# A change to a kernel

A Trainium2 kernel in raw Bass. Each change is traced through the code before it is run; then its result is given, and at the end why.

## The inputs

From the reference program:

~~~python
D_MODEL = 1024
BATCH = 1
SEQ = 256
DEPTH = 2
HEAD_DIM = 64
MIX_HALF = D_MODEL // 2
SGU_GROUPS = 4
SGU_WIDTH = MIX_HALF
SGU_GROUP_DIM = SGU_WIDTH // SGU_GROUPS
CHUNK = 128
DIFF_HEADS = MIX_HALF // (2 * HEAD_DIM)
DIFF_QK = DIFF_HEADS * 2 * HEAD_DIM
DIFF_V = DIFF_HEADS * 2 * HEAD_DIM
Q_BLOCK = 128
DIL_PAIRS = ((128, 1), (512, 4), (2048, 16))
DIL_GROUPS = len(DIL_PAIRS)
DIL_HEADS = MIX_HALF // HEAD_DIM
DIL_WIDTH = DIL_HEADS * HEAD_DIM
WIN_BLOCK = 128
CONV_WIDTH = MIX_HALF
CONV_K = 31
EVEN_IN = 2 * SGU_WIDTH + 2 * DIFF_QK + DIFF_V
ODD_IN = 2 * DIL_GROUPS * DIL_WIDTH + DIL_WIDTH + 2 * CONV_WIDTH
MIX_OUT = SGU_WIDTH + DIFF_V
N_EVEN = (DEPTH + 1) // 2
N_ODD = DEPTH // 2
N_EXPERTS = 16
N_EXPERT_GROUPS = 4
EXPERTS_PER_GROUP = N_EXPERTS // N_EXPERT_GROUPS
TOP_K = 2
EXPERT_FF = D_MODEL // 2
RMS_EPS = 1e-6
LN_EPS = 1e-5
kernel_name = 'hybrid_sgu_diffattn_dilated_conformer_moe'
~~~

The reference program's inputs, by name, type and shape:

~~~text
x: float32 [1, 256, 1024]
c: float32 [1, 1024]
norm1_g: float32 [2, 1024]
norm2_g: float32 [2, 1024]
ada_w: float32 [2, 1024, 6144]
ada_b: float32 [2, 6144]
ev_w_in: float32 [1, 1024, 2560]
ev_w_out: float32 [1, 1024, 1024]
sgu_ln_g: float32 [1, 512]
sgu_ln_b: float32 [1, 512]
sgu_w: float32 [1, 4, 128, 128]
sgu_b: float32 [1, 4, 128]
lam_q1: float32 [1, 64]
lam_k1: float32 [1, 64]
lam_q2: float32 [1, 64]
lam_k2: float32 [1, 64]
diff_subln_g: float32 [1, 128]
od_w_in: float32 [1, 1024, 4608]
od_w_out: float32 [1, 1024, 1024]
conv_w: float32 [1, 31, 512]
conv_b: float32 [1, 512]
conv_ln_g: float32 [1, 512]
conv_ln_b: float32 [1, 512]
router_w: float32 [1024, 16]
router_b: float32 [16]
moe_w_gu: float32 [2, 16, 1024, 1024]
moe_w_down: float32 [2, 16, 512, 1024]
final_g: float32 [1024]
~~~

## The kernel

This version passes the check below. Parts that the changes do not touch are left out, as marked.

~~~python
from contextlib import ExitStack
import concourse.bass as bass
from concourse import mybir
ALU = mybir.AluOpType
ACT = mybir.ActivationFunctionType
AX = mybir.AxisListType.X
F32 = mybir.dt.float32
F32R = mybir.dt.float32r
I32 = mybir.dt.int32
P = 128
D = 1024
KC = D // P
T = 2
PANELS = 7
POS = 16
SLOTS = 64
W = 512
BIG = 1e34
# ... lines 19 to 21 left out
C_C, C_NG, C_ADAB, C_CONVB, C_CLG, C_CLB = 0, 8, 40, 136, 140, 144
C_CONVW = 148
C_SGUB = C_CONVW + 4 * TAPS
C_RW = C_SGUB + 4
C_ALL = C_RW + KC * 16
# ... lines 27 to 34 stand in the diff
FIRST, SECOND = 4, 5
RANKS = [0, 1, 12, 2, 3, 6, 7, 8, 9, 10, 11, 4, 5]
# ... lines 37 to 88 left out
def t_at(l, *use):
    return l * len(T_USES) + T_USES.index(use) + 1
FIRST_ADA = [0, 2, 1, 3]
PRE = [[("ada", 0), ("ada", 2), ("in", "v"), ("in", "q"), ("ada", 1), ("ada", 3), ("ada", 4), ("ada", 5), ("in", "k"),
# ... lines 93 to 99 stand in the diff
BODY_AT = [PRE_AT[0] + len(PRE[0]), PRE_AT[1] + len(PRE[1])]
class Place:
    def __init__(self, at):
        self.slot = at % PANELS
        self.before = at // PANELS
        self.landed = 16 * (self.before + 1)
# ... lines 106 to 113 stand in the diff
class Turn:
# ... lines 115 to 120 left out
NORM_ROOT = [1, 6, 7, 9, 10]
# ... lines 122 to 128 stand in the diff
        h0 = 4 * j if t == 0 else 2 * (j - 2)
        return t, slice(h0, h0 + nh), nh, nk
    h0 = j if t == 0 else 4 * ((j - 2) // 2) + (j - 2) % 2
    return t, slice(h0, h0 + 2 * nh - 1, 2), nh, nk
def heads_of(s):
    return list(range(s.start, s.stop, s.step or 1))
def trunk(nc, x, cols, rows, router_b, ada_w, ev_w_in, ev_w_out, sgu_w, od_w_in, od_w_out, w_gu, w_down,
          final_g, out):
    ctx = ExitStack()
    with ctx:
        def sb(name, shape, dt=F32):
            return ctx.enter_context(nc.sbuf_tensor(name, shape, dt))
        def sem(name):
            return ctx.enter_context(nc.semaphore(name))
# ... lines 143 to 149 left out
        col = sb("col", [P, C_ALL])
# ... lines 151 to 153 left out
        dist = sb("dist", [P, 4, 2 * P])
        slot_no = dist[:, 0, 0:P]
        small = sb("small", [P, 896])
        flag = sb("flag", [P, 2], I32)
        HEAD, TAIL = 7168, 5632
# ... lines 159 to 166 left out
        with nc.sbuf_tensor("tail", [P, TAIL], F32) as tail:
            pass
        bank = [ctx.enter_context(nc.psum_tensor(f"bank{b}", [P, 512], F32)) for b in range(8)]
        mixT = xh[:, :, :].rearrange("p t (a n) -> p (t a) n", n=2 * P)
        def panel(s):
            return ring[:, s, :].rearrange("p (c n) -> p c n", c=KC)
        def view(off, *dims, base=scr):
            n = 1
            for d in dims:
                n *= d
            if base is scr and off >= HEAD:
                base, off = tail, off - HEAD
            v = base[:, off:off + n]
            if len(dims) == 2:
                v = v.rearrange("p (a b) -> p a b", a=dims[0])
            if len(dims) == 3:
                v = v.rearrange("p (a b c) -> p a b c", a=dims[0], b=dims[1])
            if len(dims) == 4:
                v = v.rearrange("p (a b c d) -> p a b c d", a=dims[0], b=dims[1], c=dims[2])
            return v
        sm = lambda off, *dims: view(off, *dims, base=small)
# ... lines 188 to 190 left out
        scale = lambda l, s, c: mod[:, l, 24 * s + 8 + c:24 * s + 9 + c]
# ... lines 192 to 197 left out
        nslope = sm(80, 2, 8)
        qscale = sm(96, 4)
        lamrow = sm(100, 8)
        lam_t = sm(108, 4)
        mx = sm(112, 2, 8)
        nm_ev = sm(128, 2, 8)
        den_ev = sm(144, 2, 8)
# ... lines 205 to 212 stand in the diff
        mv = sm(412, 4)
# ... lines 214 to 233 left out
        qT = [view(0, 4, 256), view(1024, 4, 256)]
        kT = [view(2048, 4, 256), view(3072, 4, 256)]
        vv = view(4096, 2, 512)
        idx = view(7168, 256).bitcast(I32)
# ... lines 238 to 245 left out
        acc_odd = [gb[:, 0, 0:W], gb[:, 0, W:2 * W]]
        acc_experts = acc_odd + [gb[:, 1, W:2 * W], view(512, W)]
        ROW_BANK = [bank[b] for b in (4, 5, 7, 4, 4, 5)]
        def acc_of(j):
            return (acc_even if j // 2 % 2 == 0 else acc_odd)[j % 2]
        sg = gb[:, 1, :].rearrange("p (c n) -> p c n", c=4)
        glu = view(5120, 4, 286)
# ... lines 253 to 259 stand in the diff
        pcur = [slots[:, k] for k in range(2)]
        pg = [view(512 * k, 2, 2 * P) for k in range(2)]
        pt = [view(1024 + 512 * k, 2, 2 * P) for k in range(2)]
# ... lines 263 to 288 left out
        panel_done = [sem(f"panel_done{s}") for s in range(PANELS)]
# ... lines 290 to 292 left out
        const_step, consts, dist_i, dist_done, sguw_masked = (sem(n) for n in (
            "const_step", "consts", "dist_i", "dist_done", "sguw_masked"))
# ... lines 295 to 299 left out
        quarter, xh_dve = sem("quarter"), sem("xh_dve")
        part_ready, acc_ready, half_ready = (sem(n) for n in ("part_ready", "acc_ready", "half_ready"))
        ada_step = sem("ada_step")
        dve_step = sem("dve_step")
# ... lines 304 to 306 left out
        turn_full, turn_free = sem("turn_full"), sem("turn_free")
        misc_full, misc_free = sem("misc_full"), sem("misc_free")
        fill_act = [sem("fill_act0"), sem("fill_act1")]
        fill_dve = [sem("fill_dve0"), sem("fill_dve1")]
        score_done, score_out, p_ready, a_ready, lam_part = (sem(n) for n in (
# ... lines 312 to 314 left out
            "vn_ready", "sgu_mixed", "aout_ready", "bout_ready"))
# ... lines 316 to 321 stand in the diff
        ov_in = [sem(f"over_in{l}") for l in range(2)]
# ... lines 323 to 349 left out
        def split(l, b):
            return (BLOCKS - 1) * l + b + 1
        def nth(l, b):
            return BLOCKS * l + b + 1
        FILLS = [[("in", n, h) for n, _ in EV_ORDER for h in range(2)] + [("out", j, t) for j in range(2) for t in range(2)],
                 [("in", n, h) for n, _ in OD_ORDER for h in range(2)] + [("out", j, t) for j in range(2) for t in range(2)]]
        DVE_EMPTIES = [{0, 1}, {"a", 0, 1}]
        def emptied(l, f):
            mine = FILLS[l][f][1] in DVE_EMPTIES[l]
            n = sum((FILLS[l][g][1] in DVE_EMPTIES[l]) == mine for g in range(f + 1))
            return (fill_dve if mine else fill_act)[l], n
        def wait_fill(eng, l, f):
            pl = pre_place(l, FILLS[l][f][:2])
            eng.wait_ge(panel_done[pl.slot], pl.done)
        def fill_bank(f, l=1):
            return bank[f % 4] if l else bank[4 + f] if f < 2 else bank[(f - 2) % 4]
        block = ctx.enter_context(nc.Block())
        @block.sync
        def _(sp):
# ... lines 369 to 372 left out
            def load_pre(l):
                offs = dict(EV_ORDER if l == 0 else OD_ORDER)
                for k, (kind, n) in enumerate(PRE[l]):
# ... lines 376 to 380 left out
                    else:
                        src = out_v[l][:, :, n * W:(n + 1) * W]
                    load(pl, panel(pl.slot), src, PRE_AT[l] + k >= PANELS)
                    if l == 0 and k == 4:
                        sp.dma_start(sgw, sgu_w[0].rearrange("g t s -> t g s")).then_inc(sguw_in, 16)
                    if l == 0 and k == 5:
                        sp.dma_start(row, rows.partition_broadcast(P)).then_inc(rows_in, 16)
                        sp.dma_start(rb_row[:, :], router_b.partition_broadcast(P)).then_inc(rb_in, 16)
            def load_front(l, n, expert):
                src = gu_v[l][1, expert]
                for c in range(4):
                    sp.dma_start(front[n][c], src[:, c * D:(c + 1) * D]).then_inc(front_in[n], 16)
            def load_body(l):
                e = {k: k for k in range(NATURAL)}
                for at, (kind, k) in enumerate(BODY[l]):
# ... lines 396 to 401 stand in the diff
                        load_front(l, 1, 1)
                    if (kind, k) == ("D", NATURAL):
                        sp.wait_ge(front_done, 3 * l + 2)
# ... lines 405 to 409 left out
                    if k not in e:
                        if k == NATURAL:
                            sp.wait_ge(order_ready, l + 1)
# ... lines 413 to 510 left out
        def _(pe):
# ... lines 512 to 519 left out
            def transposes(blocks, which=None, rows_=P):
                which = which or turn
                b = bank[6] if which is turn else bank[7]
                take(which)
                for k, src in enumerate(blocks):
                    ins = pe.transpose(b[:, k * P:(k + 1) * P], src, ident[:, :])
                give(which, ins)
# ... lines 527 to 562 left out
            def ada_sum(acc, pl):
                take(misc)
                pe.wait_ge(panel_done[pl.slot], pl.done)
                ins = column_sums(bank[7], 0, acc, ones[:, 0:1])
                give(misc, ins)
# ... lines 568 to 613 left out
            def gate_rows(l, s, halves=(0, 1)):
                for h in halves:
                    take(misc)
                    for m in range(4):
                        c = 24 * s + 16 + 4 * h + m
                        ins = pe.matmul(bank[7][:, m * P:(m + 1) * P], mod[:, l, c:c + 1].to_broadcast([P, P]),
                                        ident[:, :], start=True, stop=True)
                    give(misc, ins)
            def fill(l, f, part=None):
# ... lines 623 to 639 left out
                for c in range(first_c, first_c + (4 if part is None else 2)):
# ... lines 641 to 649 left out
                    for h in range(2):
# ... lines 651 to 653 left out
                        else:
                            for m in range(2):
                                ins = pe.matmul(banks[h][:, m * 256:(m + 1) * 256],
                                                w[:, c, (2 * h + m) * P:(2 * h + m + 1) * P], x_part[:, c, :],
                                                start=(c == 0 and m == 0), stop=(c == KC - 1), skip_group_check=True)
# ... lines 659 to 665 stand in the diff
                for step in ATT_PE[l]:
                    if step == "F":
# ... lines 668 to 673 left out
                    t, hs, nh, nk = att_fill(l, j)
                    if step[0] == "S" and l == 0:
                        if n >= 2:
                            pe.wait_ge(score_out, n)
# ... lines 678 to 702 left out
                    else:
                        if j in (0, 2):
                            take(misc)
                            if l == 0 and j == 0:
                                pe.wait_ge(*emptied(0, 7))
                        pe.wait_ge(turn_free, at_turn[n])
# ... lines 709 to 712 left out
                        for v, h in enumerate(heads):
                            for kb in range(nb):
                                for o in range(0, P, r):
                                    a = (v * nb + kb) * P + o
                                    ins = pe.matmul(bank[7][o:o + r, h * wd:(h + 1) * wd], p_[n % 2][:, a:a + r],
                                                    vv[:, kb, h * wd:(h + 1) * wd], start=(kb == 0), stop=(kb == nb - 1),
                                                    skip_group_check=True)
                        if j in (1, 5):
                            give(misc, ins)
# ... lines 722 to 727 stand in the diff
                def late_rows(*js):
                    for j in js:
                        row_products(bank[j // 2 % 2], pre_place(0, ("ada", j)))
                def late_sums():
# ... lines 732 to 736 left out
                    pe.wait_ge(panel_done[pl.slot], pl.done)
                    give(misc, column_sums(bank[7], 8, acc_of(10), ones[:, 0:1]))
                def spatial():
                    pe.wait_ge(score_out, 6)
# ... lines 741 to 781 left out
            def odd():
# ... lines 783 to 796 left out
                def conv_squares():
                    take(misc)
                    pe.wait_ge(sq_ready, 1)
                    for t in range(T):
                        for c in range(4):
                            ins = pe.matmul(bank[7][:, t:t + 1], sg[:, c, t * P:(t + 1) * P], ones[:, 0:1],
                                            start=(c == 0), stop=(c == 3))
                    give(misc, ins)
                def conv_rows():
                    take(misc)
# ... lines 807 to 828 stand in the diff
                    ins = pe.matmul(bank[6][g:g + 32, 0:2 * P], col[:, o:o + 32], hT[:, c, :], start=(c < 4), stop=(c >= 4),
                                    skip_group_check=True)
# ... lines 831 to 1065 left out
        def _(act):
            turn = Turn()
            def turn_copy(dst, n):
                act.wait_ge(turn_full, turn.value(1))
                turn.tick()
                act.activation(dst, n, ACT.Copy).then_inc(turn_free, 1)
            def square(ph, k):
                t, j = (k % 2, k // 2) if ph % 2 else (k // 2, k % 2)
                to = view(2048 + W * k, W) if ph % 2 else xh[:, t, j * W:(j + 1) * W]
                of = xs[:, t, j * W:(j + 1) * W] if ph in (0, 1, 3) else bank[4 + k][:, :]
                return act.activation(to, of, ACT.Square, accum_out=ssq4[:, t, j:j + 1])
# ... lines 1077 to 1085 stand in the diff
                for k in (0, 1, 3):
                    act.wait_ge(tail_full, 4 * l + k + 1)
# ... lines 1088 to 1091 left out
            def norm(ph):
                act.wait_ge(pow_done, NORM_ROOT[ph])
                for j in range(2):
                    of = bank[4 + j][:, :] if ph == 2 else xs[:, 0, j * W:(j + 1) * W]
                    act.activation(xh[:, 0, j * W:(j + 1) * W], of, ACT.Copy, scale=rstd[:, 0:1]).then_inc(xh_ready, 1)
# ... lines 1097 to 1107 left out
                if s == 1:
# ... lines 1109 to 1111 left out
                    act.activation(router_sum, bank[6][:, 0:2 * P], ACT.Copy).then_inc(router_out, 1)
# ... lines 1113 to 1115 left out
            def exps(l, n, j, s_, nm, den):
                t, hs, nh, nk = att_fill(l, j)
                act.wait_ge(score_out, n + 1)
                for v, h in enumerate(heads_of(hs)):
                    slope = 2.0 ** (-2 * (h // 2 + 1)) if l == 0 else 2.0 ** -(h + 1)
                    o = s_[n % 2][:, v * nk:(v + 1) * nk]
# ... lines 1122 to 1128 stand in the diff
                    j = int(step[1]) if len(step) > 1 else 0
                    n, t = base + j, att_fill(l, j)[0]
                    if step == "F":
                        if todo:
                            for f in todo.pop(0):
                                f()
                    elif step[0] == "S":
                        if l == 0:
                            exps(l, n, j, s_, nm_ev[:, t, :], den_ev[:, t, :])
                        else:
                            exps(l, n, j, s_, nm_od[:, g, 8 * t:8 * t + 8], den_od[:, g, 8 * t:8 * t + 8])
                    elif step[0] == "T":
                        w = 2 * P if l == 0 else 4 * P
                        turn_copy(p_[n % 2][:, 0:w], bank[6][:, 0:w])
            def even():
# ... lines 1144 to 1173 left out
                def u_out(h):
                    wait_fill(act, 0, 8 + h)
                    act.activation(uu[:, h, :], fill_bank(8 + h, 0)[:, :], ACT.Gelu_apprx_tanh).then_inc(fill_act[0], 1)
# ... lines 1177 to 1182 left out
            def empty_odd(f):
                _, name, h = FILLS[1][f]
                wait_fill(act, 1, f)
                b = fill_bank(f)
                if name == "gate":
# ... lines 1188 to 1221 stand in the diff
                l, a = ROUTE_ROWS[n]
                pl = body_place(l, ("A", a))
                act.wait_ge(panel_done[pl.slot], pl.done)
                act.activation(acc_experts[n % 4], ROW_BANK[n][:, :], ACT.Copy).then_inc(acc_out, 1)
            def route(l):
                act.wait_ge(lgm_ready, l + 1)
                act.activation(pr, lg, ACT.Exp).then_inc(pr_ready, 1)
# ... lines 1229 to 1310 left out
        def _(dve):
            misc = Turn()
            steps = [0]
            def step(ins):
                steps[0] += 1
                ins.then_inc(dve_step, 1)
                dve.wait_ge(dve_step, steps[0])
            def misc_in():
                dve.wait_ge(misc_full, misc.value(1))
                misc.tick()
# ... lines 1321 to 1338 left out
            def ada_out(l, j):
                misc_in()
                ada_add(l, j, bank[7]).then_inc(misc_free, 1)
# ... lines 1342 to 1344 left out
            def gates_out(s, halves=(0, 1)):
                for h in halves:
                    misc_in()
                    dve.tensor_copy(gb[:, s, h * W:(h + 1) * W], bank[7][:, :]).then_inc(misc_free, 1)
            ada = lambda j: ada_acc(acc_of(j), pre_place(0, ("ada", j)))
            def late_ada_out():
                misc_in()
                bias = col[:, C_ADAB:C_ADAB + 96].rearrange("p (l k) -> p l k", l=2)
                dve.tensor_tensor(mod[:, 0, 32:48], bank[7][:, 0:16], bias[:, 0, 32:48], ALU.add).then_inc(misc_free, 1)
            def scale_up(l, s, cs):
                o = C_NG + 8 * (2 * l + s)
                dve.wait_ge(misc_free, misc.n)
# ... lines 1357 to 1359 left out
            def open_phase(ph):
# ... lines 1361 to 1373 stand in the diff
            def tail_rstd(ph):
# ... lines 1375 to 1416 left out
            def scores(l, n, j, s_, nm, d):
# ... lines 1418 to 1433 left out
                dve.tensor_tensor(nm[:, hs], m, nslope[:, l, hs], ALU.mult).then_inc(score_out, 1)
            def at_turn_of(l, n):
# ... lines 1436 to 1441 stand in the diff
                r = rden[:, t, hs]
                step(dve.reciprocal(r, den_ev[:, t, hs]))
# ... lines 1444 to 1451 left out
            def sub_norm(t):
                misc_in()
                dve.tensor_copy(oo, bank[7][:, :]).then_inc(misc_free, 1)
                dve.wait_ge(misc_free, misc.n)
# ... lines 1456 to 1459 left out
            def sub_norm_scale(t):
# ... lines 1461 to 1464 left out
                dve.scalar_tensor_tensor(out=b4, in0=o4, scalar=1.0 - LAM_INIT,
                                         in1=row[:, R_SUBG:R_SUBG + P].unsqueeze(1).to_broadcast([P, 4, P]),
# ... lines 1467 to 1480 stand in the diff
                    o = R_LAM + 128 * k
                    step(dve.tensor_tensor(lam_p[:, k, :], row[:, o:o + 64], row[:, o + 64:o + 128], ALU.mult))
                dve.tensor_reduce(lam_t[:, 0:2], lam_p, AX, ALU.add).then_inc(lam_part, 1)
# ... lines 1484 to 1542 left out
            def odd():
# ... lines 1544 to 1558 left out
                def taps(js):
                    for j in js:
                        for c in range(4):
                            src = glu[:, c, j:j + 256]
                            w = col[:, C_CONVW + c * TAPS + j:C_CONVW + c * TAPS + j + 1]
                            if j == 0:
                                ins = dve.tensor_scalar(conv[:, c, :], src, w, col[:, C_CONVB + c:C_CONVB + c + 1],
                                                        ALU.mult, ALU.add)
                            else:
                                dve.wait_ge(conv_step, n_conv[0] - 3)
                                ins = dve.scalar_tensor_tensor(out=conv[:, c, :], in0=src, scalar=w, in1=conv[:, c, :],
                                                               op0=ALU.mult, op1=ALU.add)
                            n_conv[0] += 1
                            if n_conv[0] < 4 * TAPS:
# ... lines 1573 to 1609 stand in the diff
                       .then_inc(misc_free, 1)
                    dve.wait_ge(misc_free, misc.n)
                    dve.tensor_copy(stat[:, 1:2], mv[:, 0:1]).then_inc(pow_asked, 1)
                    dve.wait_ge(pow_done, 8)
                    for t in range(T):
                        ins = dve.tensor_scalar(sg[:, 0, t * P:(t + 1) * P], ident[:, :], mv[:, 2 + t:3 + t], None, ALU.mult)
                    ins.then_inc(diag_ready, 1)
                def conv_norm():
                    misc_in()
                    dve.tensor_tensor(conv, bank[7][:, 0:256].unsqueeze(1).to_broadcast([P, 4, 256]), conv, ALU.mult)\
# ... lines 1620 to 1652 stand in the diff
                for t in range(T):
                    ins = dve.scalar_tensor_tensor(out=tmp[:, t, :], in0=vals[:, t, :], scalar=one[:, t:t + 1],
# ... lines 1655 to 1768 left out
                def activation(b):
                    dve.wait_ge(sil_ready, nth(l, b))
                    dve.tensor_tensor(act_t[b % 2], bank[b % 2][:, 256:512], sil[b % 2], ALU.mult).then_inc(act_ready, 1)
# ... lines 1772 to 1941 left out
~~~

## The check

Each version is built for the chip and then run in the instruction-level simulator with its race detector on. The run must end, and the outputs must be finite and agree with the reference within bounds. A version can fail by a data race, a semaphore race, a deadlock, NaN or inf, wrong values, a read of memory that it has not written, or a refusal by the build. The simulator fills memory that was never written with NaN and refuses most reads of bytes that still belong to an earlier tile.

## Change 1, to the kernel above

~~~diff
--- before.py
+++ after.py
@@ -27,8 +27,10 @@
 R_LNG, R_LNB, R_SUBG, R_LAM, R_RB = 0, 512, 1024, 1152, 1408
 R_ALL = R_RB
 EV_ORDER = [("v", 512), ("q", 1024), ("k", 1536), ("vd", 2048), ("u", 0)]
-OD_ORDER = [("gate", 4096), ("a", 3584), ("v", 3072), ("q0", 0), ("k0", 1536), ("q1", 512), ("k1", 2048),
-            ("q2", 1024), ("k2", 2560)]
+OD_ORDER = [("gate", 4096), ("a", 3584), ("v", 3072), ("q1", 512), ("k1", 2048), ("q2", 1024), ("k2", 2560),
+            ("q0", 0), ("k0", 1536)]
+QK_BUFFER = {"1": 0, "2": 1, "0": 0}
+DENSE = 10
 NATURAL = 3
 SORTED = POS - NATURAL
 BLOCK = [(0,), (1,), (2,), (3, 4), (5,), (5,), (6, 7)] + [(k,) for k in range(8, 14)] + [(14, 15)]
@@ -93,7 +95,7 @@
         ("in", "vd"), ("ada", 6), ("ada", 7), ("ada", 8), ("ada", 9), ("in", "u"), ("ada", 10), ("ada", 11),
         ("out", 0), ("out", 1)],
        [("in", "gate"), ("ada", 4), ("in", "a"), ("ada", 5), ("in", "v"), ("ada", 6), ("ada", 7)]
-       + [("in", n) for n, _ in OD_ORDER[3:7]] + [("ada", 8), ("in", "q2"), ("in", "k2"), ("ada", 9),
+       + [("in", n) for n, _ in OD_ORDER[3:7]] + [("ada", 8), ("in", "q0"), ("in", "k0"), ("ada", 9),
                                                ("out", 0), ("out", 1)]]
 BODY = [body_items(True), body_items(False)]
 PRE_AT = [0, len(PRE[0]) + len(BODY[0])]
@@ -106,8 +108,9 @@
         self.done = self.before + 1
 def pre_place(l, item):
     return Place(PRE_AT[l] + PRE[l].index(item))
-FRONT_AT = [5, 3]
-FRONT_FREE = [11, 31]
+FRONT_AT = [5, 5]
+FRONT_FREE = [11, 23]
+MERGED_AT = 3
 FRONT_OF = {0: 0, 1: 1, 3: 1}
 def body_place(l, item):
     return Place(BODY_AT[l] + BODY[l].index(item))
@@ -122,7 +125,8 @@
 ATT_PE = ["S0 F T0 S2 T1 A0 A1 F T2 S4 T3 A2 A3 F T4 T5 A4 A5 F".split(),
           "S0 F T0 S2 T1 A0 A1 F T2 S4 T3 A2 A3 F T4 T5 A4 A5 F".split()]
 ATT_ACT = ["S0 S1 F T0 T1 S2 S3 F T2 T3 S4 S5 F T4 F T5 F".split(),
-           "S0 S1 F T0 T1 S2 S3 F T2 T3 S4 S5 F T4 T5 F".split()]
+           "S0 S1 F T0 T1 S2 S3 T2 T3 S4 S5 F T4 T5".split()]
+QUARTERS = [[0, 1, 2, 3], [0, 2, 1, 3]]
 def att_fill(l, j):
     nh, nk, t = (4, P, 0) if j < 2 else (2, 2 * P, 1)
     if l == 0:
@@ -205,8 +209,9 @@
         rden = sm(160, 2, 8)
         nm_od = sm(176, 3, 16)
         den_od = sm(224, 3, 16)
-        e_od = sm(272, 3, 16)
-        w_od = sm(320, 3, 16)
+        e_class = sm(272, 2, 16)
+        e_token = [sm(304 + 16 * t, 2, 8) for t in range(T)]
+        w_token = [sm(336 + 16 * t, 2, 8) for t in range(T)]
         nmin = sm(368, 16)
         wsum = sm(384, 16)
         stat = sm(400, 12)
@@ -253,7 +258,12 @@
         conv = view(7168, 4, 256)
         sc_o = [view(6272, 512), view(8192, 512)]
         pT_o = [view(8704, 512), view(9216, 512)]
-        og = view(9728, 3, 16, 64)
+        og_class, og_token = view(9728, 2, 528), view(10784, 2, 528)
+        og_second = view(10784, 2, 512)
+        v_class = mixT[:, 0:4, :]
+        class_dist = dist[:, 2, 0:2 * 64].rearrange("p (k n) -> p k n", k=2)
+        nm_class = [og_class[:, :, 512:520], nm_od[:, 1, :].rearrange("p (u h) -> p u h", u=2)]
+        den_class = [og_class[:, :, 520:528], den_od[:, 1, :].rearrange("p (u h) -> p u h", u=2)]
         hT_all = hT[:, :, :].rearrange("p c n -> p (c n)")
         x_hi, x_lo = sb("x_hi", [P, T, D], F32R), sb("x_lo", [P, T, D], F32R)
         slots = sb("slots", [P, 2, T, 4 * SLOTS], F32R)
@@ -316,6 +326,8 @@
         sq_ready, conv_ready, xc_ready, xn_ready, dout_ready, ediff_ready, e_ready, cout_ready = (sem(n) for n in (
             "sq_ready", "conv_ready", "xc_ready", "xn_ready", "dout_ready", "ediff_ready", "e_ready", "cout_ready"))
         conv_step = sem("conv_step")
+        class_full, class_out, v_turned, merged, og_turned, out_half = (sem(n) for n in (
+            "class_full", "class_out", "v_turned", "merged", "og_turned", "out_half"))
         lgm_ready, pr_ready, oh_ready, flag_ready = (sem(n) for n in ("lgm_ready", "pr_ready", "oh_ready", "flag_ready"))
         p_built, sil_ready, act_ready, y_out, tail_full, tail_free = (sem(n) for n in (
             "p_built", "sil_ready", "act_ready", "y_out", "tail_full", "tail_free"))
@@ -396,6 +408,12 @@
                     if at == FRONT_AT[l]:
                         sp.wait_ge(turn_free, FRONT_FREE[l])
                         load_front(l, 0, 0)
+                    if l == 1 and at == MERGED_AT:
+                        sp.wait_ge(merged, 1)
+                        for r in range(4):
+                            for t in range(T):
+                                o = 64 * (r % 2) + 32 * t
+                                sp.dma_start(og_token[r::4, t, :], og_class[o:o + 32, r // 2, :]).then_inc(og_turned, 16)
                     if (kind, k) == ("X", NATURAL):
                         sp.wait_ge(lo_ready, 4 * (l + 1))
                         sp.wait_ge(row_sum, 4 + 2 * l)
@@ -659,7 +677,7 @@
                 if f % 2 == 1 and part != 0:
                     ins.then_inc(panel_done[pl.slot], 1)
             def attention(l, g, between):
-                base = 6 * (g if l == 0 else g + 1)
+                base = DENSE * l
                 q, k = qT[g % 2], kT[g % 2]
                 s_, p_ = (sc, pT) if l == 0 else (sc_o, pT_o)
                 todo = list(between)
@@ -722,6 +740,47 @@
                     if step[0] == "T":
                         at_turn[n] = turn.n
             at_turn = {}
+            def class_scores(x):
+                pe.wait_ge(score_out, 6 + 2 * x)
+                if x:
+                    pe.wait_ge(class_out, x)
+                for v in range(4):
+                    for r in range(4):
+                        o, c = 256 * (r // 2) + 64 * v, 64 * (r % 2)
+                        for m in range(2):
+                            rows_, toks = slice(64 * m, 64 * m + 64), slice(64 * r, 64 * r + 64)
+                            ins = pe.matmul(bank[4 + m][c:c + 64, o:o + 64], qT[x][rows_, v, toks], kT[x][rows_, v, toks],
+                                            start=True, stop=True)
+                            if v == 3 and r == 3:
+                                ins.then_inc(score_done, 1)
+            def class_turns(x):
+                for m in range(2):
+                    n = 6 + 2 * x + m
+                    pe.wait_ge(p_ready, n + 1)
+                    transposes([sc_o[m][:, b * P:(b + 1) * P] for b in range(4)])
+                    at_turn[n] = turn.n
+            def class_values(x):
+                pe.wait_ge(turn_free, at_turn[7 + 2 * x])
+                if x == 0:
+                    pe.wait_ge(v_turned, 256)
+                for m in range(2):
+                    for v in range(2):
+                        for r in range(4):
+                            c, o = 64 * (r % 2), 256 * (r // 2) + P * v
+                            for w in range(2):
+                                half = slice(64 * w, 64 * w + 64)
+                                ins = pe.matmul(bank[4 + w][c:c + 64, o + 64 * m:o + 64 * m + 64],
+                                                pT_o[m][half, o + c:o + c + 64],
+                                                v_class[half, r, P * v + 64 * m:P * v + 64 * m + 64],
+                                                start=True, stop=True)
+                ins.then_inc(class_full, 1)
+            def out_rows(j, t):
+                pl = pre_place(1, ("out", j))
+                w = panel(pl.slot)
+                for c in range(4):
+                    ins = pe.matmul(fill_bank(18 + 2 * j + t)[:, :], mixT[:, c, t * P:(t + 1) * P], w[:, c, :],
+                                    start=False, stop=(c == 3), skip_group_check=True)
+                ins.then_inc(*((panel_done[pl.slot], 1) if t else (out_half, 1)))
             def even():
                 base = 0
                 ada = lambda j: ada_sum(acc_of(j), pre_place(0, ("ada", j)))
@@ -807,22 +866,41 @@
                     pe.wait_ge(diag_ready, 1)
                     ins = pe.matmul(bank[7][:, 0:256], ones[:, :], sg[:, 0, :], start=True, stop=True)
                     give(misc, ins)
-                ada = lambda j: (lambda: ada_sum(acc_odd[j % 2], pre_place(1, ("ada", j))))
-                attention(1, 0, [[F(10)], [F(11)], [F(12)], [F(13)]])
+                ada = lambda j: ada_sum(acc_odd[j % 2], pre_place(1, ("ada", j)))
+                class_scores(0)
+                fill(1, 10)
+                class_turns(0)
+                fill(1, 11)
+                class_values(0)
+                fill(1, 12)
+                fill(1, 13)
                 conv_sums()
                 pe.wait_ge(*emptied(1, 13))
-                attention(1, 1, [[ada(8), F(14, 0), conv_squares, F(14, 1)], [F(15, 0), conv_rows, F(15, 1)], [F(16)],
-                                 [ada(9), F(17)]])
-                gate_rows(1, 0)
+                class_scores(1)
+                ada(8)
+                fill(1, 14, 0)
+                conv_squares()
+                fill(1, 14, 1)
+                class_turns(1)
+                fill(1, 15, 0)
+                conv_rows()
+                fill(1, 15, 1)
+                class_values(1)
+                gate_rows(1, 0, (0,))
+                fill(1, 16)
+                ada(9)
+                fill(1, 17)
+                gate_rows(1, 0, (1,))
                 pe.wait_ge(*emptied(1, 17))
-                attention(1, 2, [[F(18, 0)], [F(18, 1)], [F(20, 0)], [F(20, 1)]])
+                pe.wait_ge(class_out, 2)
+                attention(1, 0, [[F(18, 0)], [F(18, 1)], [F(20, 0)], [F(20, 1)]])
                 for t in range(T):
-                    pe.wait_ge(cout_ready, 1)
-                    transposes([qT[0].rearrange("p a b -> p (a b)")[:, t * 512 + c * P:t * 512 + (c + 1) * P]
+                    pe.wait_ge(cout_ready, t + 1)
+                    transposes([qT[1].rearrange("p a b -> p (a b)")[:, t * 512 + c * P:t * 512 + (c + 1) * P]
                                 for c in range(4)])
-                pe.wait_ge(turn_free, turn.n)
-                fill(1, 19)
-                fill(1, 21)
+                    pe.wait_ge(turn_free, turn.n)
+                    for j in range(2):
+                        out_rows(j, t)
             def route(l):
                 for c in range(KC):
                     g, o = 32 * (c % 4), C_RW + 16 * (c - (c % 4 == 3))
@@ -1077,9 +1155,9 @@
             def squares(ph):
                 if ph == 0:
                     act.wait_ge(x_in, 16)
-                for k in range(4):
+                for n, k in enumerate(QUARTERS[ph // 2] if ph % 2 else range(4)):
                     if ph % 2:
-                        act.wait_ge(quarter, 4 * (ph // 2) + k + 1)
+                        act.wait_ge(quarter, 4 * (ph // 2) + n + 1)
                     ins = square(ph, k)
                 ins.then_inc(ssq_ready, 1)
             def tail_squares(l):
@@ -1122,7 +1200,7 @@
                     ins = act.activation(o, o, ACT.Exp, scale=slope, bias=nm[:, h:h + 1], accum_out=den[:, h:h + 1])
                 ins.then_inc(p_ready, 1)
             def attention(l, g, between):
-                base = 6 * (g if l == 0 else g + 1)
+                base = DENSE * l
                 s_, p_ = (sc, pT) if l == 0 else (sc_o, pT_o)
                 todo = list(between)
                 for step in ATT_ACT[l]:
@@ -1188,34 +1266,66 @@
                     ins = act.activation(sg[:, 2 * h:2 * h + 2, :], b[:, :].rearrange("p (c n) -> p c n", c=2), ACT.Sigmoid)
                 elif name == "v":
                     ins = act.activation(vv[:, h, :], b[:, :], ACT.Copy)
-                elif name[0] == "q":
+                else:
+                    to = (qT if name[0] == "q" else kT)[QK_BUFFER[name[1]]]
                     for m in range(2):
                         c = 2 * h + m
-                        ins = act.activation(qT[int(name[1]) % 2][:, c, :], b[:, m * 256:(m + 1) * 256], ACT.Copy,
-                                             scale=qscale[:, c:c + 1])
-                else:
-                    ins = act.activation(kT[int(name[1]) % 2][:, 2 * h:2 * h + 2, :],
-                                         b[:, :].rearrange("p (c n) -> p c n", c=2), ACT.Copy)
+                        dst, src = to[:, c, :], b[:, m * 256:(m + 1) * 256]
+                        if name[1] != "0":
+                            dst, src = dst.rearrange("p (r a) -> p a r", r=4), src.rearrange("p (a r) -> p a r", r=4)
+                        if name[0] == "q":
+                            ins = act.activation(dst, src, ACT.Copy, scale=qscale[:, c:c + 1])
+                        else:
+                            ins = act.activation(dst, src, ACT.Copy)
                 ins.then_inc(fill_act[1], 1)
+            def values_by_class():
+                act.wait_ge(*emptied(1, 5))
+                for r in range(4):
+                    for t in range(T):
+                        for w in range(2):
+                            o = 64 * w + 32 * t
+                            act.dma_start(v_class[o:o + 32, r, :].rearrange("p (v n) -> p v n", v=2),
+                                          vv[r::4, t, :].rearrange("p (v w n) -> p v w n", v=2, w=2)[:, :, w, :])\
+                               .then_inc(v_turned, 16)
+            def class_exps(x, m):
+                n = 6 + 2 * x + m
+                act.wait_ge(score_out, n + 1)
+                for u in range(2):
+                    for v in range(4):
+                        h, o = 2 * v + m, 256 * u + 64 * v
+                        ins = act.activation(sc_o[m][:, o:o + 64], sc_o[m][:, o:o + 64], ACT.Exp, scale=2.0 ** -(h + 1),
+                                             bias=nm_class[x][:, u, h:h + 1], accum_out=den_class[x][:, u, h:h + 1])
+                ins.then_inc(p_ready, 1)
+            def weights_exp(n, e):
+                act.wait_ge(ediff_ready, n)
+                act.activation(e, e, ACT.Exp).then_inc(e_ready, 1)
             def odd():
-                E = lambda f: (lambda: empty_odd(f))
                 for p in range(5):
                     if p != 1:
                         empty_odd(2 * p)
                         empty_odd(2 * p + 1)
-                attention(1, 0, [[], [E(10), E(11)], [], [E(12), E(13)]])
+                    if p == 2:
+                        values_by_class()
+                for m in range(2):
+                    class_exps(0, m)
+                for m in range(2):
+                    turn_copy(pT_o[m], bank[6][:, :])
+                for f in range(10, 14):
+                    empty_odd(f)
                 act.wait_ge(xc_ready, 1)
                 act.activation(sg, conv, ACT.Square).then_inc(sq_ready, 1)
-                def conv_out():
-                    act.wait_ge(xn_ready, 1)
-                    for c in range(4):
-                        act.activation(mixT[:, 4 + c, :], conv[:, c, :], ACT.Silu, scale=col[:, C_CLG + c:C_CLG + c + 1],
-                                       bias=col[:, C_CLB + c:C_CLB + c + 1]).then_inc(dout_ready, 1)
-                attention(1, 1, [[], [E(14), E(15)], [conv_out], [E(16), E(17)]])
-                def group_exp():
-                    act.wait_ge(ediff_ready, 1)
-                    act.activation(e_od, e_od, ACT.Exp).then_inc(e_ready, 1)
-                attention(1, 2, [[], [], [group_exp]])
+                for m in range(2):
+                    class_exps(1, m)
+                weights_exp(1, e_class)
+                for m in range(2):
+                    turn_copy(pT_o[m], bank[6][:, :])
+                act.wait_ge(xn_ready, 1)
+                for c in range(4):
+                    act.activation(mixT[:, 4 + c, :], conv[:, c, :], ACT.Silu, scale=col[:, C_CLG + c:C_CLG + c + 1],
+                                   bias=col[:, C_CLB + c:C_CLB + c + 1]).then_inc(dout_ready, 1)
+                for f in range(14, 18):
+                    empty_odd(f)
+                attention(1, 0, [[lambda: weights_exp(2, e_token[0])], [lambda: weights_exp(3, e_token[1])]])
                 for t in range(T):
                     mixed_T(0, t)
             def row_out(n):
@@ -1361,13 +1471,15 @@
                 scale_up(ph // 2, ph % 2, range(8)).then_inc(x_ready, 1)
             def distances():
                 rem, away = oo[:, 0:256].bitcast(I32), oo[:, 256:512]
-                for k, d in ((2, 4), (3, 16)):
-                    step(dve.tensor_single_scalar(rem, idx, d - 1, ALU.bitwise_and))
-                    step(dve.tensor_copy(away, rem))
-                    step(dve.tensor_scalar(away, away, 1.0, BIG, ALU.min, ALU.mult))
-                    dve.scalar_tensor_tensor(out=dist[:, k, :], in0=dist[:, 0, :], scalar=1.0 / d, in1=away,
+                step(dve.tensor_single_scalar(rem, idx, 3, ALU.bitwise_and))
+                step(dve.tensor_copy(away, rem))
+                step(dve.tensor_scalar(away, away, 1.0, BIG, ALU.min, ALU.mult))
+                for c in range(2):
+                    r, at = slice(64 * c, 64 * c + 64), slice(P + 64 * c, P + 64 * c + 64)
+                    dve.tensor_copy(class_dist[r, 0, :], dist[r, 0, at])
+                    dve.scalar_tensor_tensor(out=class_dist[r, 1, :], in0=dist[r, 0, at], scalar=0.25, in1=away[r, at],
                                              op0=ALU.mult, op1=ALU.add).then_inc(dist_done, 1)
-                    dve.wait_ge(dist_done, k - 1)
+                    dve.wait_ge(dist_done, c + 1)
             def tail_stats(l):
                 dve.wait_ge(tail_full, 4 * l + 3)
                 dve.bn_stats(stat[:, 0:6], bank[6][:, :]).then_inc(tail_free, 1)
@@ -1436,6 +1548,65 @@
                 if l == 0:
                     return 1 + n + 1
                 return 1 + 6 + 4 + (n - 6) + 1
+            def class_scores(x):
+                for m in range(2):
+                    n = 6 + 2 * x + m
+                    dve.wait_ge(score_done, n + 1)
+                    if n >= 8:
+                        dve.wait_ge(turn_full, at_turn_of(1, n - 2))
+                    o = sc_o[m].rearrange("p (h k) -> p h k", h=8)
+                    step(dve.tensor_tensor(o, bank[4 + m][:, :].rearrange("p (h k) -> p h k", h=8),
+                                           class_dist[:, x:x + 1, :].to_broadcast([P, 8, 64]), ALU.subtract))
+                    step(dve.tensor_reduce(mx[:, m, :], o, AX, ALU.max))
+                    dve.tensor_tensor(nm_class[x][:, :, m::2], mx[:, m, :].rearrange("p (u v) -> p u v", u=2),
+                                      nslope[:, 1, m::2].unsqueeze(1).to_broadcast([P, 2, 4]), ALU.mult).then_inc(score_out, 1)
+            def class_values(x):
+                dve.wait_ge(class_full, x + 1)
+                to = (og_class[:, :, 0:512] if x == 0 else og_second).rearrange("p u (v w n) -> p u v w n", v=2, w=2)
+                for w in range(2):
+                    ins = dve.tensor_copy(to[:, :, :, w, :], bank[4 + w][:, :].rearrange("p (u v n) -> p u v n", u=2, v=2))
+                ins.then_inc(class_out, 1)
+                dve.wait_ge(class_out, x + 1)
+            def class_maxima():
+                least = nmin.rearrange("p (u h) -> p u h", u=2)
+                step(dve.tensor_tensor(least, nm_class[0], nm_class[1], ALU.min))
+                e = e_class.rearrange("p g (u h) -> p g u h", u=2)
+                dve.tensor_tensor(e[:, 1], least, nm_class[1], ALU.subtract)
+                dve.tensor_tensor(e[:, 0], least, nm_class[0], ALU.subtract).then_inc(ediff_ready, 1)
+            def class_merge():
+                e = e_class.rearrange("p g (u h) -> p g u h", u=2)
+                of = [og_class[:, :, 0:512].rearrange("p u (h n) -> p u h n", h=8),
+                      og_second.rearrange("p u (h n) -> p u h n", h=8)]
+                dve.wait_ge(e_ready, 1)
+                dve.tensor_copy(nm_class[0], nmin.rearrange("p (u h) -> p u h", u=2))
+                for x in range(2):
+                    step(dve.tensor_tensor(den_class[x], den_class[x], e[:, x], ALU.mult))
+                dve.tensor_tensor(den_class[0], den_class[0], den_class[1], ALU.add)
+                for x in range(2):
+                    step(dve.tensor_tensor(of[x], of[x], e[:, x].unsqueeze(3).to_broadcast([P, 2, 8, 64]), ALU.mult))
+                dve.tensor_tensor(og_class[:, :, 0:512], og_class[:, :, 0:512], og_second, ALU.add).then_inc(merged, 1)
+            def token_weights(t):
+                e, w, hs = e_token[t], w_token[t], slice(8 * t, 8 * t + 8)
+                of = og_token[:, t, 0:512].rearrange("p (h n) -> p h n", h=8)
+                if t == 0:
+                    dve.wait_ge(og_turned, 128)
+                step(dve.tensor_tensor(nmin[:, hs], nm_od[:, 0, hs], og_token[:, t, 512:520], ALU.min))
+                dve.tensor_tensor(e[:, 0, :], nmin[:, hs], nm_od[:, 0, hs], ALU.subtract)
+                dve.tensor_tensor(e[:, 1, :], nmin[:, hs], og_token[:, t, 512:520], ALU.subtract).then_inc(ediff_ready, 1)
+                dve.wait_ge(e_ready, 2 + t)
+                dve.tensor_tensor(w[:, 0, :], e[:, 0, :], den_od[:, 0, hs], ALU.mult)
+                step(dve.tensor_tensor(w[:, 1, :], e[:, 1, :], og_token[:, t, 520:528], ALU.mult))
+                step(dve.tensor_tensor(wsum[:, hs], w[:, 0, :], w[:, 1, :], ALU.add))
+                step(dve.reciprocal(wsum[:, hs], wsum[:, hs]))
+                step(dve.tensor_tensor(e, e, wsum[:, hs].unsqueeze(1).to_broadcast([P, 2, 8]), ALU.mult))
+                step(dve.tensor_tensor(of, of, e[:, 1, :].unsqueeze(2).to_broadcast([P, 8, 64]), ALU.mult))
+            def token_out(t):
+                to = qT[1].rearrange("p a b -> p (a b)")[:, t * 512:(t + 1) * 512]
+                misc_in()
+                dve.tensor_tensor(to.rearrange("p (h n) -> p h n", h=8), bank[7][:, :].rearrange("p (h n) -> p h n", h=8),
+                                  e_token[t][:, 0, :].unsqueeze(2).to_broadcast([P, 8, 64]), ALU.mult).then_inc(misc_free, 1)
+                dve.wait_ge(misc_free, misc.n)
+                dve.tensor_tensor(to, to, og_token[:, t, 0:512], ALU.add).then_inc(cout_ready, 1)
             def combine(n, j):
                 t, hs, nh, nk = att_fill(0, j)
                 dve.wait_ge(p_ready, n + 1)
@@ -1467,14 +1638,17 @@
                                          op0=ALU.mult, op1=ALU.mult).then_inc(bout_ready, 1)
             def residual(l, f, k):
                 j, t = k // 2, k % 2
-                wait_fill(dve, l, f + k)
-                tmp = view(8192 + 512 * (k % 2), 512)
+                if l == 1 and t == 0:
+                    dve.wait_ge(out_half, j + 1)
+                else:
+                    wait_fill(dve, l, f + k)
+                tmp = view((9728 if l else 8192) + 512 * (k % 2), 512)
                 sem_, n = emptied(l, f + k)
                 dve.tensor_tensor(tmp, fill_bank(f + k, l)[:, :], gb[:, 0, j * W:(j + 1) * W], ALU.mult).then_inc(sem_, 1)
                 dve.wait_ge(sem_, n)
                 xx = xs[:, t, j * W:(j + 1) * W]
                 dve.tensor_tensor(xx, xx, tmp, ALU.add).then_inc(quarter, 1)
-                dve.wait_ge(quarter, 4 * l + k + 1)
+                dve.wait_ge(quarter, 4 * l + QUARTERS[l].index(k) + 1)
             def even():
                 dve.wait_ge(rows_in, 16)
                 for k in range(2):
@@ -1573,37 +1747,21 @@
                                 ins.then_inc(conv_step, 1)
                             else:
                                 ins.then_inc(conv_ready, 1)
-                def group(g, between):
-                    for j in range(6):
-                        t = att_fill(1, j)[0]
-                        scores(1, 6 + 6 * g + j, j, sc_o, nm_od[:, g, 8 * t:8 * t + 8], 1 + g)
-                        if j == 1:
-                            between[0]()
-                        if j == 5:
-                            between[2]()
-                        if j in (3, 5):
-                            tt = 0 if j == 3 else 1
-                            misc_in()
-                            dve.tensor_copy(og[:, g, 8 * tt:8 * tt + 8, :],
-                                            bank[7][:, :].rearrange("p (h n) -> p h n", h=8)).then_inc(misc_free, 1)
-                        if j == 3:
-                            between[1]()
-                    between[3]()
                 def ada_odd(j):
                     ada_acc(acc_odd[j % 2], pre_place(1, ("ada", j)))
-                nothing = lambda: None
                 ada_out(1, 6)
                 taps(range(11))
                 ada_out(1, 7)
                 taps(range(11, 22))
-                group(0, [lambda: taps(range(22, 25)), lambda: taps(range(25, 28)), lambda: taps(range(28, 31)),
-                          lambda: ada_odd(8)])
+                class_scores(0)
+                taps(range(22, 31))
+                class_values(0)
+                ada_odd(8)
                 misc_in()
                 dve.scalar_tensor_tensor(out=conv, in0=bank[7][:, 0:256].unsqueeze(1).to_broadcast([P, 4, 256]),
                                          scalar=-1.0 / 512, in1=conv, op0=ALU.mult, op1=ALU.add).then_inc(misc_free, 1)
                 dve.wait_ge(misc_free, misc.n)
                 dve.tensor_copy(stat[:, 0:1], conv[:, 0, 0:1]).then_inc(xc_ready, 1)
-                ada_out(1, 8)
                 def conv_rms():
                     misc_in()
                     dve.tensor_scalar(mv[:, 0:2], bank[7][:, 0:2], 1.0 / 512, LN_EPS, ALU.mult, ALU.add)\
@@ -1620,33 +1778,32 @@
                        .then_inc(misc_free, 1)
                     dve.wait_ge(misc_free, misc.n)
                     dve.tensor_copy(stat[:, 2:3], conv[:, 0, 0:1]).then_inc(xn_ready, 1)
-                    ada_odd(9)
-                group(1, [conv_rms, conv_norm, nothing, lambda: ada_out(1, 9)])
-                gates_out(0)
-                cc = qT[0].rearrange("p a b -> p (a b)").rearrange("p (h n) -> p h n", h=16)
-                def weighted(g):
-                    step(dve.tensor_tensor(og[:, g], og[:, g], w_od[:, g, :].unsqueeze(2).to_broadcast([P, 16, 64]), ALU.mult))
-                def group_weights():
-                    step(dve.tensor_tensor(nmin, nm_od[:, 0, :], nm_od[:, 1, :], ALU.min))
-                    step(dve.tensor_tensor(nmin, nmin, nm_od[:, 2, :], ALU.min))
-                    dve.tensor_tensor(e_od, nmin.unsqueeze(1).to_broadcast([P, 3, 16]), nm_od, ALU.subtract)\
-                       .then_inc(ediff_ready, 1)
-                    dve.wait_ge(e_ready, 1)
-                    step(dve.tensor_tensor(w_od, e_od, den_od, ALU.mult))
-                    step(dve.tensor_tensor(wsum, w_od[:, 0, :], w_od[:, 1, :], ALU.add))
-                    step(dve.tensor_tensor(wsum, wsum, w_od[:, 2, :], ALU.add))
-                    step(dve.reciprocal(wsum, wsum))
-                    step(dve.tensor_tensor(w_od, e_od, wsum.unsqueeze(1).to_broadcast([P, 3, 16]), ALU.mult))
-                    dve.wait_ge(misc_free, misc.n)
-                    weighted(0)
-                    weighted(1)
-                    step(dve.tensor_tensor(cc, og[:, 0], og[:, 1], ALU.add))
-                group(2, [nothing, nothing, group_weights, nothing])
-                dve.wait_ge(misc_free, misc.n)
-                weighted(2)
-                dve.tensor_tensor(cc, cc, og[:, 2], ALU.add).then_inc(cout_ready, 1)
+                class_scores(1)
+                ada_out(1, 8)
+                class_maxima()
+                ada_odd(9)
+                conv_rms()
+                conv_norm()
+                class_values(1)
+                gates_out(0, (0,))
+                class_merge()
+                ada_out(1, 9)
+                gates_out(0, (1,))
+                def dense_scores(j):
+                    t = att_fill(1, j)[0]
+                    scores(1, DENSE + j, j, sc_o, nm_od[:, 0, 8 * t:8 * t + 8], 1)
+                dense_scores(0)
+                dense_scores(1)
+                token_weights(0)
+                dense_scores(2)
+                dense_scores(3)
+                token_out(0)
+                dense_scores(4)
+                dense_scores(5)
+                token_weights(1)
+                token_out(1)
                 dve.wait_ge(xs_back, 4)
-                for k in range(4):
+                for k in QUARTERS[1]:
                     residual(1, 18, k)
             def first_place(vals, width, one, tmp):
                 step(dve.tensor_reduce(one, vals, AX, ALU.max))
~~~

### Trace

1. Hunks in order.
- OD_ORDER puts q1,k1,q2,k2 before q0,k0; QK_BUFFER and DENSE=10 are added.
- PRE[1] is reordered; FRONT_AT/FRONT_FREE for layer 1 become 5/23; MERGED_AT=3.
- ATT_ACT loses two F steps; QUARTERS is added.
- `e_od`/`w_od` become `e_class`, `e_token`, `w_token`; `og` becomes `og_class`, `og_token`, `og_second`; `v_class` lies in mixT, `class_dist` in dist.
- Six semaphores are added; SP sends eight DMAs for `og_token`.
- PE gains class_scores and class_values (banks 4, 5), class_turns, and out_rows (banks 0-3).
- ACT gains the 16 DMAs for v_class, class_exps and weights_exp; the fill copies permute tokens.
- DVE gains new distances, the class functions and the token functions; residual order becomes 0,2,1,3, with tmp at 9728.

2. Space. `og_class` is 9728..10784 and `og_token` 10784..11840; the tail ends at 12800. In small, e_class is 272..304, e_token 304..336 and w_token 336..368, with nmin at 368. They fit.

3. Layout. ACT stores q as `(r a)`, so token 4a+r lies at 64r+a. v_class rows 64w+32t+i hold token 128t+4i+r of head 4v+2w+m. A transposed score block puts head 2(2v+w)+m on half w, the same number. DVE copies bank 4+w to `(v w n)`, again that head. `class_dist` takes the causal 64×64 parts at column P+64c, and 0.25 with `idx & 3` gives dilation 16. Do row tiles share a bank? Class scores put row half m in bank 4+m, and values put half w in bank 4+w, so they do not.

4. Counts. Layer 0 leaves score_out at 6. Class n=6..9 raise it to 10, and dense starts at n=10. `1 + 6 + 4 + (n - 6) + 1` gives turn 12 for n=6 and 16 for n=10. Dense ends at 21, two output turns reach 23 = FRONT_FREE. v_turned is 16×16=256; og_turned is 8×16=128. Each wait uses the full total, as the Trainium skill's DMA page requires.

5. Misc order. PE gives conv_sums, ada 8, conv_squares, conv_rows, gate half 0, ada 9, gate half 1. DVE consumes the conv sum, ada_out 8, conv_rms, conv_norm, gate 0, ada_out 9, gate 1. These match. Gate half 1 overwrites acc_odd[1] only after ada_out 9 has consumed its column sums.

6. Does SP reach MERGED_AT? Body places 0..2 wait for slots of k2, ada8 and q0 (positions 10, 11, 12 of PRE[1]), all finished without `merged`. The merge follows class_values(1), whose turn copies follow weights_exp(1), fed by class_maxima. No cycle appears. PE's wait for q1/k1 to be emptied before class_scores(0) is not in the printed lines.

7. DVE dependences. This file orders dependent DVE instructions explicitly: `step` waits on dve_step after each; taps wait on conv_step; class_values waits on class_out. The Trainium skill's VectorE page says the drain between instructions does not make a same-engine read-after-write safe without a semaphore.
So what follows the last write of scores? It ends `dve.tensor_tensor(nm[:, hs], m, nslope[:, l, hs], ALU.mult).then_inc(score_out, 1)`, and the function returns there, with no DVE wait on score_out.

8. Run DVE at the dense part: dense_scores(0), dense_scores(1), token_weights(0). For j=1, att_fill gives heads 1,3,5,7 of t=0, so the last instruction of dense_scores(1) writes nm_od[:,0,1:8:2] and raises score_out to 12. Next comes `dve.wait_ge(og_turned, 128)`, then `step(dve.tensor_tensor(nmin[:, hs], nm_od[:, 0, hs], og_token[:, t, 512:520], ALU.min))`, with hs 0..7. It reads those four columns. Does og_turned imply the write has landed? Its DMAs follow `merged`, raised before dense_scores(0), so it does not. The e_ready wait comes after this read.

9. The same for t=1: dense_scores(5) writes heads 5 and 7 at nm_od columns 13 and 15. token_weights(1) skips the og_turned wait and reads columns 8..15 at once. No semaphore stands between write and read.
How did the removed code fare? group_weights also followed scores for j=5, but its first `step` read only nm_od 0 and 1. That step waited for its own completion behind the group 2 write, before the second instruction read nm_od[:,2]. That intervening wait is gone. The new first instruction is itself the consumer.

10. class_maxima reads nm_class[1] after class_scores(1), with ada_out(1, 8) between. The misc_full wait there comes from PE and says nothing of DVE's score_out 10. Whether ada_add contains a wait is not shown, so this place stays open; steps 8 and 9 do not need it.

11. Output rows. F(18) and F(20) run before, and out_rows continues with start=False into banks 2,3,0,1. out_half is raised for t=0, j=0 and 1, matching `out_half, j + 1`. quarter waits are 5,6,7,8 via QUARTERS index, matching the new order.

12. Does residual's other wait follow the order too? `sem_, n = emptied(l, f + k)` counts fills in FILLS order. DVE_EMPTIES[1] is {"a",0,1}: f=2,3 give 1,2; f=18,19,20,21 give 3,4,5,6. For k=0, f=18: the increment makes 3 and the wait is 3. For k=2, f=20: the increment makes 4, but `dve.wait_ge(sem_, n)` asks 5. The fifth increment is DVE's own, from k=1 after this wait. DVE stops there, given one increment per fill as the count assumes. That is a certain hang.

13. Ranking. Two faults stand. The unordered read of nm_od comes at token_weights(0), before any residual; it holds on every schedule, since no semaphore joins the two instructions. The hang at residual k=2 is equally certain but is reached only after both token_out calls. With the race detector on, the expected first failure is the data race on nm_od; should the detector accept queue order on DVE, the hang would take its place. A pass is very unlikely.

Verdict before the run: it fails with a data race (chance of passing: 3 in 100).

### Result

The version failed with a data race.

~~~text
RaceCondition: Single-core race (core 0)
READ(small) without proper synchronization with prior op WRITE(small) which is DVE instruction #589, but this READ is only synchronized with DVE instructions through #588.
Prior Instruction I-6847 : DVE TensorTensor wait:S[dve_step]>=107 out=[dt.float32@small_set+193:[[896, 128], [2, 8]]] in=[dt.float32@small_set+120:[[896, 128], [1, 8]], dt.float32@small_set+89:[[896, 128], [0, 2], [2, 4]]] op=AluOpType.mult  update:S[score_out]++1
Current Instruction I-6850 : DVE TensorTensor out=[dt.float32@small_set+368:[[896, 128], [1, 16]]] in=[dt.float32@tail_set+3072:[[5632, 128], [528, 2], [1, 8]], dt.float32@small_set+192:[[896, 128], [1, 16]]] op=AluOpType.min  update:S[dve_step]++1
~~~

## Trying a fix

Step 10 left this place open; the message settles it. The prior write, DVE instruction #589, starts at `small` column 193 = 176 + 16 + 1: `nm_class[1][:, :, 1::2]` for n=9. It raises `score_out` to 10. The current read at column 192 is the first `min` of `class_maxima`, synchronized only through #588. The new call order puts just `ada_out(1, 8)` between them, and its `misc_full` wait counts PE's work. DVE must wait for `score_out` 10; doing so in `class_maxima` leaves the `class_scores` loop unchanged. Steps 8 and 9 name the same slip in `token_weights`, where the counts are DENSE+2 = 12 and DENSE+6 = 16. Step 12's separate hang is cured by counting `emptied` by position in QUARTERS, giving 3, 4, 5, 6.

~~~diff
--- before.py
+++ after.py
@@ -1570,4 +1570,5 @@
             def class_maxima():
                 least = nmin.rearrange("p (u h) -> p u h", u=2)
+                dve.wait_ge(score_out, DENSE)
                 step(dve.tensor_tensor(least, nm_class[0], nm_class[1], ALU.min))
                 e = e_class.rearrange("p g (u h) -> p g u h", u=2)
@@ -1591,4 +1592,5 @@
                 if t == 0:
                     dve.wait_ge(og_turned, 128)
+                dve.wait_ge(score_out, DENSE + 2 + 4 * t)
                 step(dve.tensor_tensor(nmin[:, hs], nm_od[:, 0, hs], og_token[:, t, 512:520], ALU.min))
                 dve.tensor_tensor(e[:, 0, :], nmin[:, hs], nm_od[:, 0, hs], ALU.subtract)
@@ -1644,5 +1646,5 @@
                     wait_fill(dve, l, f + k)
                 tmp = view((9728 if l else 8192) + 512 * (k % 2), 512)
-                sem_, n = emptied(l, f + k)
+                sem_, n = emptied(l, f + QUARTERS[l].index(k))
                 dve.tensor_tensor(tmp, fill_bank(f + k, l)[:, :], gb[:, 0, j * W:(j + 1) * W], ALU.mult).then_inc(sem_, 1)
                 dve.wait_ge(sem_, n)
~~~

The three `score_out` counts, 10, 12 and 16, are reached by DVE writes issued before each wait, so they order the reads and cannot block. The `emptied` counts become 3, 4, 5, 6 in execution order, and layer 0 keeps its own. The remaining risk is in parts the first run never reached: left-out waits on the emptied banks, the token DMAs, the reuse of `qT[1]` and the split output rows. That keeps the chance moderate. Chance of passing: 66 in 100.

The patched version passed the check.

The pass confirms that the three edits together satisfy the simulator's check; the patched version was not run on a chip. The patch cures the race with waits on completion of DVE's own writes, and these are no wider than the reads need. The `token_weights` waits and the `emptied` edit were not tested alone, and the hang was never reached in a run. No part of the change is given up. The printed lines show no further place to mend.

## Why change 1 failed

The message supplies the rule: a DVE read of an earlier DVE write must be synchronized with DVE instructions through that write. Before the change, `group_weights` first ran a `step` on groups 0 and 1, and that wait covered group 2.

Chip harm at the reported pair is unclear: the VectorE page says one intervening DVE op removed the stale read, and `ada_out` puts one there. `token_weights(1)` has none after the write (not run).

The trace in hindsight. Steps 7 to 9 found the missing rule, but the reported place is the one step 10 left open because of left-out `ada_add` lines. Step 13 is false in "Two faults stand" (besides the hang, three reads are unordered: in `class_maxima` and in both calls of `token_weights`) and in taking `token_weights(0)` for the first failure: `class_maxima` comes earlier. Step 12's hang stands on recount, but no run reached it; the patched version does not have it. Step 11 assumed that the unprinted `fill` leaves all four banks ready for start=False; the pass agrees with that.

To carry over. When a change adds a DVE reader of a value whose last write only increments a semaphore for another engine, check that a DVE wait that covers that write, or an explicit drain, stands before the first read. When a loop's order changes, recompute every count derived from the old index.
